# A change to a kernel

A Trainium2 kernel in Tile. Each change is traced through the code before it is run; then its result is given, and at the end why.

## The inputs

From the reference program:

~~~python
D_MODEL = 1024
BATCH = 1
SEQ = 256
DEPTH = 2
SGU_CHUNK = 128
SGU_GROUPS = 4
SGU_WIDTH = 512
SGU_GROUP_W = SGU_WIDTH // SGU_GROUPS
SSM_WIDTH = 512
SSM_GROUP = 16
SSM_GROUPS = SSM_WIDTH // SSM_GROUP
SSM_STATE = 64
DT_MIN = 0.001
DT_MAX = 0.1
ATT_HEADS = 8
HEAD_DIM = 64
ATT_WIDTH = ATT_HEADS * HEAD_DIM
MOBA_BLOCK = 256
MOBA_TOPK = 3
Q_CHUNK = 128
N_BRANCH = 3
IN_COLS = 2 * SGU_WIDTH + SSM_WIDTH + 3 * ATT_WIDTH + N_BRANCH * D_MODEL
D_FF = -(-8 * D_MODEL // (3 * 256)) * 256
DN_ALPHA = (2 * DEPTH) ** 0.25
DN_BETA = (8 * DEPTH) ** -0.25
LN_EPS = 1e-5
NEG_INF = -1e30
DEPTH_2 = 1
CTX_LEN = 256
GRID_W = 64
H_M = 8
D_HM = 64
W_M = H_M * D_HM
H_R = 8
D_HR = 64
W_R = H_R * D_HR
MIX_W = W_M + W_R
W_LORA = 64
A_LORA = 64
G_LORA = 128
CONV_K = 3
CONV_CH = 2 * W_M + 3 * W_R
SECTION_WIDTHS = (W_M, W_M, W_R, W_R, W_R, W_M, W_M, 4 * H_M, W_LORA, W_LORA, A_LORA, G_LORA)
IN_COLS_2 = sum(SECTION_WIDTHS)
CHUNK = 64
N_GROUPS = 4
E_PER_GROUP = 8
def setup_inputs(seed=0):
    out = dict(first_inputs(seed))
    for name, value in second_inputs(seed + 1).items():
        if name != "x":
            out[name + "_2"] = value
    return out
def setup_inputs(seed=0):
    import zlib
    import numpy as np
    out = dict(_drawn_inputs(seed))
    spreads = {}
    factors = {'sgu_ln_g': 5.478,
     'sgu_ln_b': 7.02,
     'sgu_b': 4.491,
     'ssm_lambda_re': 64.0,
     'ssm_lambda_im': 28.896,
     'ssm_log_dt': 27.24,
     'ssm_b_re': 37.44,
     'ssm_b_im': 35.856,
     'ssm_c_re': 23.56,
     'ssm_c_im': 30.296,
     'glu_b': 25.149,
     'm_bias_i_2': 3.523,
     'm_norm_w_2': 3.095,
     'r_kk_2': 35.754,
     'r_ka_2': 3.331,
     'r_norm_w_2': 3.056,
     'r_norm_b_2': 14.485,
     'ln2_b_2': 2.823,
     'rt_g_b_2': 4.578,
     'rt_e_b_2': 12.711}
    for name, (base, spread) in spreads.items():
        noise = np.random.default_rng([zlib.crc32(name.encode()), seed]).standard_normal(out[name].shape)
        drawn = base * np.exp(spread * noise) if base else spread * noise
        out[name] = jnp.asarray(drawn.astype(out[name].dtype))
    for name, factor in factors.items():
        out[name] = (out[name] * factor).astype(out[name].dtype)
    return out
~~~

## The kernel

This version passes the check below. Parts that the changes do not touch are left out, as marked.

~~~python
import math
from contextlib import ExitStack, contextmanager
import concourse.bass as bass
import concourse.tile as tile
from concourse import mybir
from concourse._compat import with_exitstack
F32 = mybir.dt.float32
F32R = mybir.dt.float32r
BF16 = mybir.dt.bfloat16
I32 = mybir.dt.int32
AF = mybir.ActivationFunctionType
# ... lines 12 to 17 stand in the diff
RSQRT_MAGIC = float(0x5F3759DF)
GELU_C = math.sqrt(2.0 / math.pi)
def bc(ap, n):
    return ap.unsqueeze(len(ap.shape)).to_broadcast(list(ap.shape) + [n])
def f32(ap):
    return ap.bitcast(F32)
class Kern:
    def __init__(self, ctx, tc):
# ... lines 26 to 28 left out
        self.sp = ctx.enter_context(tc.tile_pool(name="small", bufs=2, reuse_waits="tile"))
# ... lines 30 to 44 left out
    def raws(self, n):
        self.n += 1
        with self.tc.tile_pool(name=f"raw{self.n}", bufs=1, reuse_waits="tile") as self.wp:
# ... lines 48 to 50 left out
    def parts(self, n):
        self.n += 1
        with self.tc.tile_pool(name=f"parts{self.n}", bufs=1, reuse_waits="tile") as self.hp:
# ... lines 54 to 56 left out
    def banks(self, **n):
        self.n += 1
        with self.tc.tile_pool(name=f"psum{self.n}", bufs=1, space=bass.MemoryType.PSUM, reuse_waits="tile") as self.pp:
# ... lines 60 to 68 left out
    def step(self, gen, tags, rate):
        old, self.tags = self.tags, tags
        alive = all([next(gen, self) is not self for _ in range(rate)])
# ... lines 72 to 75 left out
    def run(self, gen):
        for _ in gen:
            self.tick()
    def finish(self, gen):
        for o in self.others:
            if o[0] is gen:
                while self.step(*o):
                    pass
        self.others = [o for o in self.others if o[0] is not gen]
    def mm(self, out, lhsT, rhs, start=True, stop=True):
# ... lines 86 to 94 left out
    def ts(self, out, a, s1, op0, s2=None, op1=None):
        if op1 is None:
            self.nc.vector.tensor_scalar(out=out, in0=a, scalar1=s1, scalar2=None, op0=op0)
        else:
            self.nc.vector.tensor_scalar(out=out, in0=a, scalar1=s1, scalar2=s2, op0=op0, op1=op1)
# ... lines 100 to 103 left out
    def split(self, hi, lo, src, scale=None):
        if scale is None:
# ... lines 106 to 115 left out
        raw = self.wp.tile([P, a, b], F32, tag="raw", name=f"raw{self.n}", bufs=self.RAW)
# ... lines 117 to 122 left out
            hi.append(self.hp.tile([P, g, b], F32R, tag="whi", name=f"whi{self.n}_{i}", bufs=2 * self.HL))
# ... lines 124 to 129 left out
    def mm3(self, out, lh, ll, rh, rl, start, stop):
        self.mm(out, lh, rh, start=start, stop=False)
        self.mm(out, lh, rl, start=False, stop=False)
        self.mm(out, ll, rh, start=False, stop=stop)
    def proj_T(self, w, x, evac, tag="acc"):
# ... lines 135 to 153 left out
    def proj_N(self, w, x, evac, tag="acc"):
# ... lines 155 to 157 left out
        for c in range(N // 512):
            ps = [self.psum(tag=tag) for _ in range(2)]
            for kh in range(kc):
                hi, lo = self.load_w(w[kh * 512:(kh + 1) * 512, c * 512:(c + 1) * 512]
                                     .rearrange("(k p) c -> p k c", p=P), 4, 512)
                for k in range(4):
                    kk = kh * 4 + k
                    for h in range(2):
                        ts_ = slice(h * P, h * P + P)
                        o = ps[h]
                        ah, al = self.col(xh, kk)[:, ts_], self.col(xl, kk)[:, ts_]
                        self.mm(o, ah, hi(k), start=kk == 0, stop=False)
                        self.mm(o, ah, lo(k), start=False, stop=False)
                        self.mm(o, al, hi(k), start=False, stop=kk == kc * 4 - 1)
# ... lines 172 to 188 left out
        at, starts = 0, []
# ... lines 190 to 202 left out
    def ln_stats(self, x, width, eps, name):
# ... lines 204 to 210 left out
        rs = self.sp.tile([P, 2], F32, tag="ln_rs", name=f"rs_{name}")
# ... lines 212 to 214 left out
        for i in range(3):
            self.stt(t, y, a, y, ALU.mult, ALU.mult)
            self.stt(y if i < 2 else rs[:, 0:1], t, 1.5, y, ALU.add, ALU.mult)
        self.stt(rs[:, 1:2], mv[:, 0:1], -1.0, rs[:, 0:1], ALU.mult, ALU.mult)
        return mv, rs
    def bcast_row(self, out, row):
        self.nc.sync.dma_start(out, row.unsqueeze(0).to_broadcast([P, row.shape[0]]))
# ... lines 222 to 230 left out
class Residual:
    def __init__(self, kk, x_old, alpha, name, xp):
        self.kk, self.x_old, self.alpha, self.name, self.xp = kk, x_old, alpha, name, xp
        self.x = x_old
    def add(self, h, c, ps):
        s = slice(c * 512, (c + 1) * 512)
        self.kk.stt(self.x[:, h, s], self.x_old[:, h, s], self.alpha, ps, ALU.mult, ALU.add)
# ... lines 238 to 241 left out
    def norm(self, eps):
        kk = self.kk
        self.xn = self.xp.tile([P, 2, D], F32, tag="xn", name=f"xn_{self.name}", bufs=1)
        for h in range(2):
            _, rs = kk.ln_stats(self.x[:, h], D, eps, f"{self.name}{h}")
            kk.act(self.xn[:, h], self.x[:, h], AF.Identity, scale=rs[:, 0:1], bias=rs[:, 1:2])
        return self.xn
    def affine(self):
        kk = self.kk
# ... lines 251 to 254 left out
def to_T(kk, xn, gT, bT, name, xp):
# ... lines 256 to 258 left out
    for b in range(4):
# ... lines 260 to 266 left out
        if gT is None:
# ... lines 268 to 274 left out
class Block1:
# ... lines 276 to 280 left out
    EPS = 1e-5
    def __init__(self, kk, a, xp, half):
        self.kk, self.a, self.xp, self.half = kk, a, xp, half
# ... lines 284 to 287 left out
        nd_i = kk.wp.tile([P, 384], I32, tag="raw", name="nd_i", bufs=kk.RAW)
# ... lines 289 to 292 left out
        for at, n, base in ((0, P, 0), (P, T, P)):
# ... lines 294 to 308 left out
        nc.vector.tensor_reduce(out=self.odd[:, 1:2], in_=b16[:, 0:4], axis=AX.X, op=ALU.add)
        kk.ts(self.odd[:, 0:1], self.odd[:, 1:2], -1.0, ALU.mult, 1.0, ALU.add)
    def load(self, l, dma):
        kk, a, sp = self.kk, self.a, self.xp
        raw = sp.tile([96, P], F32, tag="s5raw", name=f"s5raw{l}", bufs=1)
# ... lines 314 to 319 left out
        for i, n in enumerate(("ssm_b_re", "ssm_b_im")):
# ... lines 321 to 323 left out
        for i, n in enumerate(("ssm_c_re", "ssm_c_im")):
            dma(cc[:, i], a[n][l].rearrange("(q g) h p -> (g h) q p", q=4))
        self.loaded = (raw, dtr, bb, cc)
    def s5_params(self, l):
        kk, a = self.kk, self.a
        nc, sp = kk.nc, self.mp
        raw, dtr, bb, cc = self.loaded
# ... lines 331 to 337 left out
        dt, th, r, s1, c1, cr, ci, m, t0, t1, are, t2, lre, lim = (w[:, i] for i in range(14))
# ... lines 339 to 354 left out
        kk.act(t0, th, AF.Sin, scale=0.5)
# ... lines 356 to 383 left out
        tmp = sp.tile([P, 16, 8], F32, tag="s5tmp", name=f"s5tmp{l}", bufs=1)
        for tab, n, at in ((small, 4, 1), (big, 3, 5)):
            nc.vector.memset(tab[:, 0, :, 0:1], 1.0)
            nc.vector.memset(tab[:, 1, :, 0:1], 0.0)
            for i in range(n):
# ... lines 389 to 391 left out
                C2, S2, tm = tab[:, 0, :, v:2 * v], tab[:, 1, :, v:2 * v], tmp[:, :, 0:v]
# ... lines 393 to 429 left out
    def s5_quartet(self, l, q, pr, u, y, dcol):
        kk = self.kk
# ... lines 432 to 473 left out
        bg = [bc(pr["big"][:, i, j4], 16) for i in range(2)]
        kk.tt(v4(cos), bg[0], sm[0])
        kk.tt(v4(t0), bg[1], sm[1])
        kk.tt(cos, cos, t0, ALU.subtract)
        yield
        kk.tt(v4(sin), bg[0], sm[1])
        kk.tt(v4(t0), bg[1], sm[0])
# ... lines 481 to 512 left out
        for j in range(4):
            s = slice(32 * j, 32 * j + 32)
            for i, h in enumerate((hr, hi)):
# ... lines 516 to 523 left out
        kk = self.kk
        th = self.a4("th", (P, 8, T), tag="th", bufs=1)
        return th, kk.proj_T(w, xT, lambda m, ps: kk.act(th[:, m], ps, AF.Tanh, scale=0.5))
    def branch(self, w, th, br, merged, first):
        kk = self.kk
# ... lines 529 to 534 left out
        kk.run(kk.proj_T(w, br, ev))
    def br_tiles(self, n):
        return (self.a4(f"brh{n}", dt=F32R, tag="brh", bufs=1), self.a4(f"brl{n}", dt=F32R, tag="brl", bufs=1))
    def attention(self, l, qT, kz, v, br):
        kk = self.kk
        nc, sp = kk.nc, self.mp
        for b in range(4):
# ... lines 542 to 544 left out
            for i in range(2):
# ... lines 546 to 550 left out
                for hf, s in ((0, slice(0, P)), (1, slice(P, 384))):
                    c = 2 * i + hf
                    nc.vector.tensor_reduce(out=st[:, 0, c:c + 1], in_=sc[:, i, s], axis=AX.X, op=ALU.max)
# ... lines 554 to 578 left out
    def sgu(self, l, u, v, br):
        kk, a = self.kk, self.a
# ... lines 581 to 583 left out
        bs, wT = (cs[:, i].rearrange("p (g t) -> p g t", g=4) for i in (2, 3))
        kk.bcast_row(g, a["sgu_ln_g"][l])
        kk.bcast_row(b, a["sgu_ln_b"][l])
        kk.gp(bs, a["sgu_b"][l].unsqueeze(0).to_broadcast([P, 4, P]))
# ... lines 588 to 593 left out
        for n in range(2):
            _, rs = kk.ln_stats(v[:, n], 512, self.EPS, f"sgu{l}{n}")
            kk.ts(v[:, n], v[:, n], rs[:, 0:1], ALU.mult, rs[:, 1:2], ALU.add)
# ... lines 597 to 599 left out
        for i in range(2):
# ... lines 601 to 606 left out
            kk.tt(m, ps.rearrange("p (g n t) -> p g n t", g=2, n=2),
                  bs[:, 2 * i:2 * i + 2].unsqueeze(2).to_broadcast([P, 2, 2, P]), ALU.add)
# ... lines 609 to 612 left out
    def s5(self, l, pr, u, y, vec, at_d):
        kk = self.kk
        for q in range(4):
            yield from self.s5_quartet(l, q, pr, u[:, q], y[:, q], vec[:, at_d + q:at_d + q + 1])
# ... lines 617 to 619 left out
        kk, a = self.kk, self.a
# ... lines 621 to 631 left out
    BG = {"mm": "bg", "acc": "bg", "pu": "bg"}
    def vectors(self, l):
        a = self.a
        return self.kk.vec_load([a[n][l] for n in ("ln1_g", "ln1_b", "ln2_g", "ln2_b", "ssm_d", "glu_b")], f"b1_{l}")
    def mixer(self, l, xT, vec, at):
        kk, a, xp = self.kk, self.a, self.xp
        nc = kk.nc
        w_in = a["w_in"][l]
        with kk.tc.tile_pool(name=f"mix{l}", bufs=1, reuse_waits="tile") as mp:
# ... lines 641 to 643 left out
            kk.run(kk.proj_T(w_in[:, 1024:1536], xT, lambda m, ps: nc.scalar.copy(
# ... lines 645 to 648 left out
            kk.run(kk.proj_T(w_in[:, 1536:2048], xT, lambda m, ps: kk.act(qT[:, m], ps, AF.Copy, scale=0.125)))
# ... lines 650 to 653 left out
            kk.run(kk.proj_T(w_in[:, 2048:2560], xT, ev_k))
            v = self.a4("v", (P, 2, 512))
            kk.run(kk.proj_N(w_in[:, 2560:3072], xT, lambda h, c, ps: nc.scalar.copy(v[:, h], ps)))
# ... lines 657 to 659 left out
            kk.run(g)
# ... lines 661 to 664 left out
            kk.run(kk.proj_T(w_in[:, 0:512], xT, lambda m, ps: kk.gelu(u[:, m], ps, [P, T], mp)))
            vs = self.a4("sv", (P, 2, 512))
            kk.run(kk.proj_N(w_in[:, 512:1024], xT, lambda h, c, ps: kk.gelu(vs[:, h], ps, [P, 512], mp)))
# ... lines 668 to 670 left out
            kk.run(g)
# ... lines 672 to 678 left out
            kk.run(self.glu(l, y, br, vec, at[5]))
            kk.run(g)
# ... lines 681 to 686 left out
    def rest(self, l, x, mix, vec, at, beside, rate):
        kk, a, xp = self.kk, self.a, self.xp
        with kk.tc.tile_pool(name=f"ffn{l}", bufs=1, reuse_waits="tile") as fp:
# ... lines 690 to 692 left out
            kk.run(kk.proj_N(a["w_out"][l], mix, res.add))
# ... lines 694 to 704 left out
    def ffn(self, l, xT, old, res, fp):
        kk, a = self.kk, self.a
        w1, w3, w2 = a["ffn_w1"][l], a["ffn_w3"][l], a["ffn_w2"][l]
        xh, xl = xT
        acc = [[kk.psum(tag="acc") for _ in range(2)] for _ in range(2)]
# ... lines 710 to 729 left out
        def down(c, hh, hl):
            hi, lo = kk.load_w(w2[c * 256:(c + 1) * 256].rearrange("(k p) c -> p k c", p=P), 2, 1024)
            for k in range(2):
                for h in range(2):
                    ts_ = slice(h * P, h * P + P)
                    for c2 in range(2):
                        o = acc[h][c2]
# ... lines 737 to 750 left out
class Block2:
# ... lines 752 to 755 left out
    EPS = 1e-6
# ... lines 757 to 762 left out
    def __init__(self, kk, a, half):
        self.kk, self.a, self.half = kk, a, half
        self.dp = kk.ctx.enter_context(kk.tc.tile_pool(name="dram", bufs=1, space=bass.MemoryType.DRAM))
        cp = kk.cp
        self.have = set()
# ... lines 768 to 773 left out
    def consts(self):
        kk, a = self.kk, self.a
# ... lines 776 to 794 left out
        nc.vector.tensor_reduce(out=self.eye16, in_=kk.ident.rearrange("p (b j) -> p j b", j=16), axis=AX.X, op=ALU.add)
# ... lines 796 to 799 left out
        for d in range(2):
            t = cp.tile([P, 2, 64], F32, name=f"mt{d}_{v}")
# ... lines 802 to 828 left out
    def gate_consts(self):
        kk, a = self.kk, self.a
# ... lines 831 to 842 left out
        for d in range(2):
            for j, n in enumerate(("m_bias_i_2", "m_bias_f_2")):
                nc.sync.dma_start(self.gbias[32 * d:32 * d + 8, j:j + 1], a[n][0, d].unsqueeze(1))
    def t_(self, pool, name, shape, dt=F32, tag=None, bufs=1):
        self.kk.n += 1
        return pool.tile(list(shape), dt, tag=tag or name, name=f"{name}{self.kk.n}", bufs=bufs)
    def ada(self, j0, j1):
        kk, a, cp = self.kk, self.a, self.kk.cp
        nc = kk.nc
        w, b = a["w_ada_2"][0], a["b_ada_2"][0]
        with kk.tc.tile_pool(name=f"ada{j0}", bufs=1, reuse_waits="tile") as ap, kk.const(ap):
# ... lines 854 to 869 left out
            for j in range(j0, j1):
                s, h = j // 2, j % 2
                ps = kk.psum(tag="acc")
                for kh in range(2):
                    kk.n += 1
                    raw = kk.wp.tile([P, 4, 512], F32, tag="raw", name=f"raw{kk.n}", bufs=kk.RAW)
# ... lines 876 to 882 left out
                tmp = self.t_(ap, "ada_tmp", [P, 512])
                nc.scalar.copy(tmp, ps)
                if s not in (2, 5):
                    ps = kk.psum()
                    for q in range(4):
                        kk.tr(ps[:, q * P:(q + 1) * P], tmp[:, q * P:(q + 1) * P])
                    nc.vector.tensor_reduce(
                        out=self.modT[:, s, 4 * h:4 * h + 4],
                        in_=ps.rearrange("p (q g r) -> p q r g", q=4, g=4)[:, :, 0:2], axis=AX.X, op=ALU.add)
# ... lines 892 to 898 stand in the diff
                yield
            for s in range(j0 // 2, j1 // 2):
                if s not in (2, 5):
                    i = 8 * s - 4 * j0
                    kk.stt(self.modT[:, s], self.modT[:, s], 1.0 if s in (1, 4) else 0.0, bc(bT[:, i:i + 8], 2),
                           ALU.add, ALU.add)
    def mod_cols(self, which, pool):
# ... lines 906 to 909 left out
    def taps_load(self):
        kk = self.kk
# ... lines 912 to 914 left out
        return [kk.vec_load([w], f"cw{i}_{kk.n}") for i, w in enumerate((cw[0:n0], cw[n0:9 * self.CONV_CH]))]
# ... lines 916 to 922 left out
        kk, a = self.kk, self.a
# ... lines 924 to 927 left out
    def small_done(self, loaded, lat):
        kk, a = self.kk, self.a
# ... lines 930 to 934 left out
        if lat:
            self.gB = self.t_(kk.cp, "gB", [P, 512])
            nc.sync.dma_start(self.gB, a["r_gB_2"][0])
        v, at = kk.vec_done(loaded)
        self.v = {n: v[:, s:s + 4] for n, s in zip(("w00", "w01", "a0", "kk", "ka", "bonus", "gw", "gb", "mw"), at)}
        sc = self.t_(kk.cp, "rsc", [P, 5, 4])
        for j, n in enumerate(("w00", "w01", "a0")):
# ... lines 942 to 947 left out
    def conv(self, out, src, blk, grid):
        kk = self.kk
        R, W = (4, 64) if grid else (1, 256)
        o = out.rearrange("p (r w) -> p r w", r=R)
        s = src.rearrange("p (r w) -> p r w", r=R)
        kk.act(out, src, AF.Copy, scale=self.tap(1, 1, blk))
        for i in range(3) if grid else (1,):
            for j in range(3):
# ... lines 956 to 959 left out
                c0, c1 = max(0, -dj), W - max(0, dj)
                kk.stt(o[:, r0:r1, c0:c1], s[:, r0 + di:r1 + di, c0 + dj:c1 + dj], self.tap(i, j, blk),
                       o[:, r0:r1, c0:c1], ALU.mult, ALU.add)
    def conv_proj(self, out, w, xT, blk0, grid, pool, then=None):
        kk = self.kk
        def ev(m, ps):
            t = self.t_(pool, "cv_in", [P, T], bufs=3)
            kk.nc.scalar.copy(t, ps)
            o = out[:, m] if then is None else self.t_(pool, "cv_out", [P, T], bufs=2)
            self.conv(o, t, blk0 + m, grid)
            if then is not None:
                then(m, o)
        yield from kk.proj_T(w, xT, ev)
    def silu(self, x, scale, pool):
        kk = self.kk
        t = self.t_(pool, "silu_t", [P, T], bufs=2)
        kk.act(t, x, AF.Tanh, scale=0.5)
        kk.stt(t, t, 1.0, x, ALU.add, ALU.mult)
        kk.act(t, t, AF.Copy, scale=0.5 * scale)
        return t
    def tail(self, seg, xT, pool, mp, lat):
        kk, a = self.kk, self.a
# ... lines 982 to 984 left out
        nw = 4 if lat else 3
        banks = [kk.psum(tag="acc") for _ in range(2)]
        ps = [banks[i // 2][:, (i % 2) * T:(i % 2) * T + T] for i in range(nw)]
# ... lines 988 to 1002 left out
        if lat:
# ... lines 1004 to 1016 left out
        kk.act(t, t, AF.Exp, scale=-1.0)
        kk.act(t, t, AF.Ln, bias=1.0)
# ... lines 1019 to 1031 left out
        kk = self.kk
        ps = kk.psum()
        for h in range(2):
            kk.tr(ps[:, h * 64:h * 64 + 64], rows[:, h * P:(h + 1) * P])
        t = self.t_(pool, name, [P, 2, 64])
        kk.nc.vector.tensor_copy(t, ps[:, 0:P].rearrange("p (h r) -> p h r", h=2))
        return t
    def v_aug(self, v, w, xT):
        kk = self.kk
# ... lines 1041 to 1047 stand in the diff
        kha = self.t_(pool, "rw_kha", [P, 4, T])
        kmod = self.t_(pool, "rw_kmod", [P, 4, T])
        ss = kk.psum()
        for b in range(4):
            kap = self.t_(tp, "rw_kap", [P, T], tag="lw")
# ... lines 1053 to 1061 stand in the diff
            kk.stt(t_, t_, -0.5, a_, ALU.mult, ALU.mult)
            kk.stt(r_, t_, 1.5, r_, ALU.add, ALU.mult)
        for b in range(4):
            ps = kk.psum()
            kk.mm(ps[:, 0:T], self.hselT[:, b], r_)
            kk.mm(ps[:, T:2 * T], self.aB[:, b * P:(b + 1) * P], seg["la"])
            av = self.t_(tp, "rw_a", [P, T], tag="cum")
            kk.act(av, ps[:, T:2 * T], AF.Tanh, scale=0.5, bias=self.v["a0h"][:, b:b + 1])
            kk.ts(av, av, 0.5, ALU.mult, 0.5, ALU.add)
            km = self.t_(tp, "rw_km", [P, T], tag="ef")
            kk.ts(km, av, self.v["ka"][:, b:b + 1], ALU.mult, self.v["1-ka"][:, b:b + 1], ALU.add)
            kk.tt(kmod[:, b], km, rk[:, b])
            kk.stt(rk[:, b], rk[:, b], self.v["-kk"][:, b:b + 1], ps[:, 0:T], ALU.mult, ALU.mult)
            kk.stt(kha[:, b], rk[:, b], -1.0, av, ALU.mult, ALU.mult)
            yield
        seg["kha"], seg["kmod"] = kha, kmod
        vz = self.t_(pool, "rw_vz", [P, 4, 4, P])
        for b in range(4):
            ps = kk.psum()
            for h in range(2):
                kk.tr(ps[:, h * P:(h + 1) * P], seg["rv"][:, b, h * P:(h + 1) * P])
            for c in range(4):
                o = 64 * (c % 2)
                nc.scalar.copy(vz[64:128, b, c], ps[o:o + 64, (c // 2) * P:(c // 2 + 1) * P])
            yield
        seg["vz"] = vz
    def lanes(self, work):
        kk, i = self.kk, 0
        while work:
# ... lines 1091 to 1103 stand in the diff
        work, n = [], len(bs)
        N16 = t("N16", [P, n, 4, 16])
        R16 = t("R16", [P, n, 4, 16])
        c4 = lambda x: x.rearrange("p (c t) -> p c t", c=4)
        for bi, b in enumerate(bs):
            ps = kk.psum()
            kk.mm(ps[:, 0:T], self.wB[64 * d:64 * d + 64, b * P:(b + 1) * P], seg["tw"][64 * d:64 * d + 64])
            lw = short("lw", [P, T])
            kk.act(lw, ps[:, 0:T], AF.Tanh, scale=0.5, bias=self.v[f"w0{d}h"][:, b:b + 1])
            kk.ts(lw, lw, -0.5 * self.DECAY, ALU.mult, -0.5 * self.DECAY, ALU.add)
            c = short("cum", [P, T])
            rv = (lambda x: x) if d == 0 else (lambda x: x[:, ::-1])
            nc.vector.tensor_tensor_scan(out=rv(c), data0=rv(self.reset[d]), data1=rv(lw), initial=0.0,
                                         op0=ALU.mult, op1=ALU.add)
            kk.tt(lw, c, lw, ALU.subtract)
            kk.act(lw, lw, AF.Exp)
            ef = short("ef", [P, T])
            kk.tt(c4(ef), c4(c)[:, :, end:end + 1].to_broadcast([P, 4, 64]), c4(c), ALU.subtract)
# ... lines 1122 to 1128 stand in the diff
            rl = None
            if lat:
                ep = short("ep", [P, T], "lw")
                kk.act(ep, c, AF.Exp)
                rl = t("RL", [P, 4, 2, 64], n)
                kk.tt(ep, seg["rr"][:, b], ep)
                for h in range(2):
                    kk.act(rl[:, :, h], c4(ep), AF.Copy, scale=self.half[:, h:h + 1])
# ... lines 1137 to 1139 left out
            for j, key in enumerate(("kha", "kmod")):
                kk.tt(bk[:, :, j], c4(seg[key][:, b]), c4(c))
                kk.tt(bt[:, :, j], c4(seg[key][:, b]), c4(ef))
            btT = t("BTT", [P, 4, P], n)
# ... lines 1144 to 1147 left out
            mt = t("MT", [P, 4, 2, P] if lat else [P, 4, 2, 64], n)
            msk = self.mt_mask[d]
            for q in range(2):
                ps = kk.psum()
                w = P if lat else 64
                pv = ps[:, 0:4 * w].rearrange("p (c h t) -> p c h t", c=2, h=2)
                for c_ in range(2):
                    lhs = bk[:, 2 * q + c_].rearrange("p a b -> p (a b)")
                    kk.mm(pv[:, c_, :, 0:64], lhs, al[:, 2 * q + c_])
                    if lat:
                        kk.mm(pv[:, c_, :, 64:128], lhs, rl[:, 2 * q + c_])
                mv = mt[:, 2 * q:2 * q + 2].rearrange("p c h t -> p (c h) t")
                kk.tt(mv, ps[:, 0:4 * w].rearrange("p (x t) -> p x t", x=4),
                      msk.rearrange("p a b -> p (a b)")[:, 0:w].unsqueeze(1).to_broadcast([P, 4, w]))
            lt = t("LT", [P, 4, 64], n)
            for h in range(2):
                nc.vector.tensor_copy(lt[64 * h:64 * h + 64], mt[0:64, :, h, 0:64])
            n16 = short("n16t", [P, 4, 4, 16], "lw")
            kk.tt(n16, lt.rearrange("p c (b j) -> p c b j", j=16),
                  self.bm4.unsqueeze(1).unsqueeze(3).to_broadcast([P, 4, 4, 16]))
            nc.vector.tensor_reduce(out=N16[:, bi], in_=n16.rearrange("p c b j -> p c j b"), axis=AX.X, op=ALU.add)
            work.append((b, al, rl, btT, mt, lt, pc))
            yield
        Rv = R16.rearrange("p b c j -> p (b c) j")
        Nv = N16.rearrange("p b c j -> p (b c) j")
        nc.vector.tensor_copy(Rv, self.eye16.unsqueeze(1).to_broadcast([P, 4 * n, 16]))
        for i in (range(15, 0, -1) if d == 0 else range(0, 15)):
            j = slice(i, 16) if d == 0 else slice(0, i + 1)
            B = t("Bsh", [P, 4 * n, 16])[:, :, j]
            nc.vector.stream_shuffle(out=B, in_=Rv[:, :, j], mask=[i] * 16 + [16 + i] * 16)
            kk.tt(B, B, Nv[:, :, i:i + 1].to_broadcast(list(B.shape)))
# ... lines 1179 to 1187 stand in the diff
        S = self.S[d][:, b]
        t = lambda name, shape, tag=None: self.t_(pool, name, shape, tag=tag)
        flat = lambda x: x.rearrange("p c t -> p (c t)")
        C = range(4)
        def four(f):
            ps = kk.psum()
            for c in C:
                f(c, ps[:, c * P:(c + 1) * P])
            return ps
        RB = t("RB", [P, 4, P])
        kk.tt(RB.rearrange("p c (b j) -> p c b j", j=16), R16.unsqueeze(2).to_broadcast([P, 4, 8, 16]),
              self.bd16.rearrange("p (b j) -> p b j", j=16).unsqueeze(1).to_broadcast([P, 4, 8, 16]))
        LB = []
        for m in (self.m32, self.m64):
            LB.append(t("LB", [P, 4, P]))
            kk.tt(LB[-1].rearrange("p c (h t) -> p c h t", h=2), lt.unsqueeze(2).to_broadcast([P, 4, 2, 64]),
                  m.rearrange("p (h t) -> p h t", h=2).unsqueeze(1).to_broadcast([P, 4, 2, 64]))
        T16 = t("T16", [P, 4, P])
        ps = four(lambda c, o: kk.tr(o, RB[:, c]))
        nc.scalar.copy(flat(T16), ps)
        X = t("X", [P, 4, P])
        ps = four(lambda c, o: kk.mm(o, LB[0][:, c], T16[:, c]))
        nc.scalar.copy(flat(X), ps)
        ps = four(lambda c, o: kk.mm(o, X[:, c], RB[:, c]))
        kk.tt(flat(RB), flat(RB), ps, ALU.add)
        yield
        T16 = t("T16", [P, 4, P])
        ps = four(lambda c, o: kk.tr(o, RB[:, c]))
        nc.scalar.copy(flat(T16), ps)
        X2 = t("X", [P, 4, P])
        ps = four(lambda c, o: kk.mm(o, LB[1][:, c], T16[:, c]))
        nc.scalar.copy(flat(X2), ps)
        ps = four(lambda c, o: kk.mm(o, X2[:, c], RB[:, c]))
        kk.tt(flat(RB), flat(RB), ps, ALU.add)
        yield
        AB = t("AB", [P, 4, P], "X")
        ps = four(lambda c, o: kk.tr(o, al[:, c].rearrange("p h t -> p (h t)")))
        nc.scalar.copy(flat(AB), ps)
        GT = t("GT", [P, 4, P], "LB")
        ps = four(lambda c, o: kk.mm(o, AB[:, c], RB[:, c]))
# ... lines 1228 to 1234 stand in the diff
                kk.mm(ps[64 * h:64 * h + 64, c * 64:c * 64 + 64], mt[64:128, c, h, 0:64], vz[64:128, c, 64 * h:64 * h + 64])
        nc.scalar.copy(flat(W), ps[:, 0:256])
# ... lines 1237 to 1243 stand in the diff
        order = list(C if d == 0 else reversed(C))
        SS = t("SS", [P, 4, 64], "T16")
        nc.scalar.copy(SS[:, 0], S)
        st = [SS[:, i] for i in range(4)] + [S]
        for i, c in enumerate(order):
            pu = kk.psum(tag="pu")
            for h in range(2):
                kk.mm(pu[0:64, hs[h]], RB[:, c, hs[h]], W[:, c], start=h == 0, stop=False)
            for h in range(2):
                kk.mm(pu[0:64, hs[h]], GT[:, c, hs[h]], st[i], start=False, stop=h == 1)
            nc.scalar.copy(UV[0:64, c], pu[0:64, 0:P])
            pS = kk.psum(tag="pu")
            for h in range(2):
                kk.mm(pS[hs[h], 0:64], BTT[:, c, hs[h]], UV[:, c, hs[h]])
            kk.stt(st[i + 1], st[i], pc[:, c:c + 1], pS[:, 0:64], ALU.mult, ALU.add)
            yield
        if y is not None:
            py = kk.psum(tag="py")
            for i, c in enumerate(order):
                o = 64 * (c % 2)
                for h in range(2):
                    yo = py[o:o + 64, (c // 2) * P + 64 * h:(c // 2) * P + 64 * h + 64]
                    kk.mm(yo, rl[:, c, h], st[i], start=True, stop=False)
                    kk.mm(yo, mt[:, c, h, 64:128], UV[:, c, hs[h]], start=False, stop=True)
            yb = y[:, :, b * P:(b + 1) * P]
            pv = py[:, 0:T].rearrange("p (f e) -> p f e", f=2)
# ... lines 1270 to 1274 left out
    def headnorm(self, x, eps, pool):
        kk = self.kk
        nc = kk.nc
        for hf in range(2):
            xv = x[:, hf].rearrange("p (h d) -> p h d", d=64)
            st = self.t_(pool, "hn_st", [P, 3, 8], bufs=2)
            nc.vector.tensor_reduce(out=st[:, 0], in_=xv, axis=AX.X, op=ALU.add)
# ... lines 1282 to 1285 left out
            nc.vector.tensor_reduce(out=st[:, 1], in_=sq.rearrange("p (h d) -> p h d", d=64), axis=AX.X, op=ALU.add)
# ... lines 1287 to 1289 left out
    def context(self):
        kk, a = self.kk, self.a
# ... lines 1292 to 1296 left out
        with kk.tc.tile_pool(name="ctx_m", bufs=1, reuse_waits="tile") as mp:
# ... lines 1298 to 1302 left out
            for h in range(2):
                _, rs = kk.ln_stats(x[:, h], D, self.EPS, f"ctx{h}")
                kk.ts(x[:, h], x[:, h], rs[:, 0:1], ALU.mult, rs[:, 1:2], ALU.add)
            yield from self.ada(0, 4)
# ... lines 1307 to 1312 left out
            yield from self.tail(seg, xT, mp, mp, False)
# ... lines 1314 to 1320 left out
            yield from self.conv_proj(None, w[:, 512:1024], xT, 4, False, mp, ev_k)
            yield from self.conv_proj(seg["rk"], w[:, 1536:2048], xT, 12, False, mp)
            yield from self.conv_proj(seg["rv"], w[:, 2048:2560], xT, 16, False, mp)
# ... lines 1324 to 1326 left out
            yield from self.v_aug(va, w[:, 2560:3072], xT)
            A = self.t_(mp, "c_A", [64, 3])
            nc.vector.tensor_reduce(out=A[:, 0:1], in_=seg["a"], axis=AX.X, op=ALU.max)
# ... lines 1330 to 1355 left out
    def context_rw(self, d):
        kk, a = self.kk, self.a
        nc = kk.nc
        with kk.tc.tile_pool(name="ctx_r", bufs=1, reuse_waits="tile") as rp:
            small = self.small_load()
            seg = {}
            for n, w in self.wait.items():
                seg[n] = self.t_(rp, f"c_{n}", [P, 4, T] if n[0] == "r" else list(w.shape))
                nc.sync.dma_start(seg[n].rearrange("p a t -> p (a t)") if n[0] == "r" else seg[n], w)
            self.consts()
# ... lines 1366 to 1374 stand in the diff
        rows = self.t_(pool, "ml_rows", [P, 3, T])
        nc.vector.memset(rows[64:128], 0.0)
        M, lint, em = (rows[0:64, i] for i in range(3))
        av, b = seg["a"], seg["b"]
        self.scan(M, av, av, self.mctx, ALU.max, ALU.max)
        kk.tt(em, b, M, ALU.add)
        kk.act(em, em, AF.Exp, scale=-1.0)
# ... lines 1382 to 1385 left out
        for bp in range(4):
# ... lines 1387 to 1392 left out
            for d in range(2):
# ... lines 1394 to 1406 left out
                for i in range(2):
# ... lines 1408 to 1426 left out
                    for th in range(2):
                        use = [s for s in (0, 1) if rng[s][0] <= th * P < rng[s][1]]
                        for n, s in enumerate(use):
# ... lines 1430 to 1447 left out
    def lat_in(self, x, seg, mix, mp, pool):
        kk, a = self.kk, self.a
# ... lines 1450 to 1453 left out
        for h in range(2):
            _, rs = kk.ln_stats(x[:, h], D, self.EPS, f"lat{h}")
            kk.ts(xn[:, h], x[:, h], rs[:, 0:1], ALU.mult, rs[:, 1:2], ALU.add)
        scale, shift = self.mod_cols(0, mp)
        xT = to_T(kk, xn, scale, shift, "lat", mp)
        kk.run(self.tail(seg, xT, pool, mp, True))
# ... lines 1460 to 1462 left out
        kk.run(self.conv_proj(None, w[:, 0:512], xT, 0, True, mp, ev_q))
# ... lines 1464 to 1468 left out
        kk.run(self.conv_proj(None, w[:, 512:1024], xT, 4, True, mp, ev_k))
        va = t("l_va", [P, 2, self.H, 65])
        kk.run(self.v_aug(va, w[:, 2560:3072], xT))
        hm = t("l_hm", [P, 2, 512])
        ml = kk.beside(self.mlstm(seg, qT, kz, va, hm, mp), {"qk": "bg", "po": "mm"}, 3)
        kk.run(self.conv_proj(seg["rk"], w[:, 1536:2048], xT, 12, True, mp))
        kk.run(self.conv_proj(seg["rv"], w[:, 2048:2560], xT, 16, True, mp))
        kk.run(self.conv_proj(seg["rr"], w[:, 1024:1536], xT, 8, True, mp))
# ... lines 1477 to 1480 left out
        kk.run(kk.proj_T(w[:, 3072:3584], xT, ev_mo))
# ... lines 1482 to 1490 left out
    def mixer(self, x):
        kk, a = self.kk, self.a
        nc = kk.nc
        with kk.tc.tile_pool(name="lat", bufs=1, reuse_waits="tile") as pool:
            seg = {}
            y = self.t_(pool, "l_y", [P, 2, 512])
            for n in ("rk", "rv", "rr"):
                seg[n] = self.t_(pool, f"l_{n}", [P, 4, T])
            mix = [self.t_(pool, f"mix_m{i}", [P, 4, T], F32R) for i in range(2)]
            with kk.raws(3), kk.parts(2), kk.tc.tile_pool(name="lat_m", bufs=1, reuse_waits="tile", side="right") as mp:
                self.lat_in(x, seg, mix, mp, pool)
            with kk.raws(2):
# ... lines 1503 to 1512 stand in the diff
                        ps = kk.psum()
# ... lines 1514 to 1522 stand in the diff
                kk.bcast_row(g1, self.rows[2])
                self.headnorm(y, self.GN_EPS, op)
                mr = [self.t_(op, f"mix_r{i}", [P, 4, T], F32R) for i in range(2)]
                for b in range(4):
                    ps = kk.psum()
                    for h in range(2):
                        kk.tr(ps[:, h * P:(h + 1) * P], y[:, h, b * P:(b + 1) * P])
# ... lines 1530 to 1542 left out
                kk.run(kk.proj_N(a["w_out_2"][0], ([mix[0], mr[0]], [mix[1], mr[1]]), ev))
                res.norm(self.EPS)
                res.affine()
    def route(self, x, mp):
        kk, a = self.kk, self.a
# ... lines 1548 to 1558 left out
        with kk.tc.tile_pool(name="route", bufs=1, reuse_waits="tile") as pool:
# ... lines 1560 to 1566 left out
            row = t("r_row", [P, P + 1])
            nc.vector.tensor_copy(row, io_i[:, T:T + P + 1])
            pid = row[:, P:P + 1]
# ... lines 1570 to 1596 left out
            rs = []
            for h in range(2):
# ... lines 1599 to 1604 left out
                rs.append(kk.ln_stats(x[:, h], D, self.EPS, f"moe{h}")[1])
            for h in range(2):
                kk.act(xn[:, h], x[:, h], AF.Identity, scale=rs[h][:, 0:1], bias=rs[h][:, 1:2])
# ... lines 1608 to 1614 left out
            for h in range(2):
                kk.tr(ps[:, h * 64:h * 64 + 36], lgT[:, h * P:(h + 1) * P])
                kk.stt(lg[:, h], rsum, rs[h][:, 1:2], rb, ALU.mult, ALU.add)
            for h in range(2):
                kk.stt(lg[:, h], ps[:, h * 64:h * 64 + 36], rs[h][:, 0:1], lg[:, h], ALU.mult, ALU.add)
# ... lines 1620 to 1681 left out
            tmp = t("r_tmp", [P, 2, 2, 32])
            kk.tt(tmp, oh, rk[:, 0:2].unsqueeze(2).to_broadcast([P, 2, 2, 32]))
            nc.vector.tensor_reduce(out=sr[:, 0].rearrange("p (h k) -> p h k", h=2), in_=tmp, axis=AX.X, op=ALU.add)
            for i, n in ((1, 2), (2, 3)):
                kk.tt(tmp.rearrange("p h k e -> p (h k) e"), oh.rearrange("p h k e -> p (h k) e"),
                      nb[:, n:n + 1].to_broadcast([P, 4, 32]))
                nc.vector.tensor_reduce(out=sr[:, i].rearrange("p (h k) -> p h k", h=2), in_=tmp, axis=AX.X,
# ... lines 1689 to 1703 left out
            self.X = {}
# ... lines 1705 to 1724 left out
            for n in range(4):
                ohr, ohs = t("r_ohr", [P, P], bufs=2), t("r_ohs", [P, NT], bufs=2)
                kk.ts(ohr, row[:, 0:P], rank[:, n:n + 1], ALU.is_equal)
# ... lines 1728 to 1732 left out
        kk = self.kk
# ... lines 1734 to 1738 left out
        kk, a = self.kk, self.a
# ... lines 1740 to 1753 left out
        kk = self.kk
# ... lines 1755 to 1759 left out
    def next_w(self, w):
        kk = self.kk
        if not self.ahead:
            return kk.load_w(*w)
        raw, a, b = self.ahead.pop(0)
        if self.later:
            n = self.later.pop(0)
# ... lines 1767 to 1771 left out
    def gather(self, j, mp, sp, n=4):
        kk = self.kk
        t = lambda name, shape, dt=F32, bufs=1: self.t_(mp, name, shape, dt, bufs=bufs)
        at = t("m_at", [P, 4])
# ... lines 1776 to 1781 left out
        X = self.t_(sp, f"m_X{n}", [P, KD, n, 2, 64], F32R, bufs=min(n, 2))
        for k in range(KD):
            ps = kk.psum(tag="bg" if n > 1 or k % 2 else "mm")
            for i, xp in enumerate((self.xh, self.xl)):
# ... lines 1786 to 1789 left out
            if n == 1 and k % 2:
                kk.nc.vector.tensor_copy(X[:, k], pv[:, 0:n])
            else:
                kk.nc.scalar.copy(X[:, k], pv[:, 0:n])
            yield
        for i in range(n):
            self.X[j + i] = X[:, :, i]
    def slot_up(self, j, mp, X, between):
        kk = self.kk
        w = self.chunks(j)
        G = self.t_(mp, "m_G", [P, 2, 512])
        for n in range(2):
            ps = kk.psum()
            for q in range(2):
                hi, lo = self.next_w(next(w))
                for k in range(4):
                    d = 4 * q + k
                    xb = X[:, d].rearrange("p i r -> p (i r)")
                    if d < KD - 1:
                        kk.mm(ps, xb, hi(k), start=d == 0, stop=False)
                    kk.mm(ps[0:64], X[:, d, 0], lo(k), start=False, stop=False)
# ... lines 1811 to 1815 left out
    def slot_hidden(self, mp, G):
        kk = self.kk
        t = lambda name, shape, dt=F32, bufs=1: self.t_(mp, name, shape, dt, bufs=bufs)
        ps = kk.psum(tag="bg")
# ... lines 1820 to 1832 left out
        kk = self.kk
# ... lines 1834 to 1851 left out
    def slot_add(self, j, mp, Y, acc, start, stop):
        kk = self.kk
# ... lines 1854 to 1858 left out
        for h in range(2):
            for c in range(2):
                kk.mm(acc[2 * h + c], o[:, h * P:(h + 1) * P], Y[:, c * 512:(c + 1) * 512], start=start, stop=stop)
            yield
    def slots(self, j0, j1, mp, x):
        kk = self.kk
        acc = [kk.psum(tag="acc") for _ in range(4)]
# ... lines 1866 to 1872 left out
        for j in range(j0, j1 + 2):
            up, down, add = j < j1, j0 <= j - 1 < j1, j0 <= j - 2
            adds = self.slot_add(j - 2, mp, Y.pop(j - 2), acc, j - 2 == j0, j - 1 == j1) if add else iter(())
            if up:
                G, w[j] = self.slot_up(j, mp, self.X.pop(j), lambda n: next(adds, None))
# ... lines 1878 to 1884 left out
            for i, _ in enumerate(more):
# ... lines 1886 to 1889 left out
            if down:
                Y[j - 1] = self.slot_down(j - 1, mp, H.pop(j - 1), w.pop(j - 1))
            if up:
                H[j] = self.slot_hidden(mp, G)
        for h in range(2):
            for c in range(2):
                s = slice(c * 512, (c + 1) * 512)
                f = self.t_(mp, "m_G", [P, 2, 512])[:, 0]
                kk.tt(f, acc[2 * h + c], self.g2[:, s])
                kk.tt(x[:, h, s], x[:, h, s], f, ALU.add)
    def moe(self, x, out):
        kk, a = self.kk, self.a
        nc = kk.nc
        with kk.tc.tile_pool(name="moe", bufs=1, reuse_waits="tile") as mp:
            self.mp = mp
            self.route(x, mp)
            with kk.tc.tile_pool(name="slots", bufs=1, reuse_waits="tile") as sp:
# ... lines 1907 to 1918 left out
                for h in range(2):
                    y = x[:, h]
                    _, rs = kk.ln_stats(y, D, self.EPS, f"fin{h}")
                    kk.act(y, y, AF.Identity, scale=rs[:, 0:1], bias=rs[:, 1:2])
# ... lines 1923 to 1926 left out
def two_blocks_kernel(ctx, tc, *args):
    nc = tc.nc
    a, out = dict(zip(_INS, args)), args[-1]
    kk = Kern(ctx, tc)
# ... lines 1931 to 1939 left out
    early.enter_context(kk.banks(acc=4, mm=2, bg=2))
    kk.ep = early.enter_context(tc.tile_pool(name="early", bufs=1, reuse_waits="tile", side="right"))
    with kk.const(p2):
        b2 = Block2(kk, a, half)
    def beside(d):
        if d == 0:
            with tc.tile_pool(name="ctx_a", bufs=1, reuse_waits="tile") as cp, kk.const(cp):
                yield from b2.context()
        with tc.tile_pool(name="ctx_b", bufs=1, reuse_waits="tile") as cp, kk.const(cp):
            yield from b2.context_rw(d)
    with tc.tile_pool(name="one", bufs=1, reuse_waits="tile") as p1, kk.const(p1), kk.raws(3), kk.parts(2):
# ... lines 1951 to 1961 left out
    with tc.tile_pool(name="mixer", bufs=1, reuse_waits="tile") as p3, kk.const(p3):
# ... lines 1963 to 1968 left out
    with kk.raws(7), kk.parts(3), kk.banks(acc=4, mm=4):
        kk.tags = {"bg": "mm"}
# ... lines 1971 to 1979 left out
def kernel(**inputs):
# ... lines 1981 to 1983 left out
    from concourse import mybir as _mybir
    from concourse.bass_utils import run_bass_kernel_spmd as _run
# ... lines 1986 to 1991 left out
    for i, (shape, dtype) in enumerate(_OUTS):
# ... lines 1993 to 1998 left out
~~~

## The check

Each version is built for the chip and then run in the instruction-level simulator with its race detector on. The run must end, and the outputs must be finite and agree with the reference within bounds. A version can fail by a data race, a semaphore race, a deadlock, NaN or inf, wrong values, a read of memory that it has not written, or a refusal by the build. The simulator fills memory that was never written with NaN and refuses most reads of bytes that still belong to an earlier tile. Tile gives a tile its slot at its first write; tiles of one tag take their slots in the order in which the code first writes them, while other ready work may be reordered; a deadlock over slots is found when the kernel is built.

## Change 1, to the kernel above

~~~diff
--- before.py
+++ after.py
@@ -12,6 +12,7 @@
 ALU = mybir.AluOpType
 AX = mybir.AxisListType
 P = 128
+NP = 5
 T = 256
 D = 1024
 KD = D // P
@@ -892,7 +893,7 @@
                 if s >= 2:
                     ps = kk.psum()
                     kk.mm(ps[0:32], sel, tmp)
-                    row = self.t_(ap, "ada_row", [1, 512])
+                    row = self.t_(ap, "ada_row", [1, 512], tag="ada_tmp")
                     kk.gp(row, b[j * 512:(j + 1) * 512].unsqueeze(0))
                     kk.stt(row, ps[0:1], 1.0 if s == 4 else 0.0, row, ALU.add, ALU.add)
                     kk.gp(self.rows[s:s + 1, h * 512:(h + 1) * 512], row)
@@ -1041,7 +1042,7 @@
         kk.nc.vector.memset(v[:, :, :, 64:65], 1.0)
         yield from kk.proj_N(
             w, xT, lambda h, c, ps: kk.nc.scalar.copy(v[:, h, :, 0:64], ps.rearrange("p (h d) -> p h d", d=64)))
-    def rw_shared(self, seg, pool, tp):
+    def rw_shared(self, seg, pool, tp, tp2, rs):
         kk = self.kk
         nc = kk.nc
         rk = seg["rk"]
@@ -1053,9 +1054,8 @@
             kk.act(kap, rk[:, b], AF.Square, scale=self.v["kk"][:, b:b + 1])
             kk.mm(ss[0:8, 0:T], self.hsel[:, b], kap, start=b == 0, stop=b == 3)
         yield
-        rs = self.t_(tp, "rw_rs", [8, 3, T], tag="rw_rs")
-        kk.ts(rs[:, 0], ss[0:8, 0:T], 1e-24, ALU.max)
-        r_, a_, t_ = rs[:, 1], rs[:, 0], rs[:, 2]
+        r_, a_, t_ = (self.t_(tp2, f"rw_{n}", [8, T], tag=n) for n in rs)
+        kk.ts(a_, ss[0:8, 0:T], 1e-24, ALU.max)
         kk.ts(r_.bitcast(I32), a_.bitcast(I32), -0.5, ALU.mult, RSQRT_MAGIC, ALU.add)
         for _ in range(3):
             kk.tt(t_, r_, r_)
@@ -1091,13 +1091,31 @@
             work = [w for w in work if w[2] > i or kk.step(w[0], w[1], 1)]
             i += 1
             yield
-    def rw_lane(self, seg, jobs, pool, tmp, y=None):
-        for d, bs in jobs:
-            yield from self.rw_job(seg, d, bs, pool, tmp, y)
-    def rw_job(self, seg, d, bs, pool, tmp, y):
+    def rw_pipe(self, seg, preps, tmps, pools, y, banks):
+        ready, done = {}, set()
+        n = len(preps)
+        def before(p):
+            for j in range(p, 8, 2):
+                while j >= n and j - n not in done:
+                    yield
+                ready[j] = yield from self.rw_prep(seg, j % 2, (j // 2,), preps[j % n], tmps[p], True)
+        def after(i):
+            for j in (i, i + 4):
+                while j not in ready:
+                    yield
+                work, R16 = ready.pop(j)
+                yield from self.rw_pair(seg, j % 2, work[0][0], pools[i], preps[j % n], *work[0][1:], R16[:, 0], y, 1)
+                done.add(j)
+        tags = lambda b: {t: b for t in ("mm", "pu", "py")}
+        return self.lanes([(before(p), tags(banks[p]), 5 * p) for p in range(2)] +
+                          [(after(i), tags(banks[2 + i]), 0) for i in range(4)])
+    def rw_job(self, seg, d, bs, pool):
+        work, R16 = yield from self.rw_prep(seg, d, bs, pool, pool, False)
+        for i, x in enumerate(work):
+            yield from self.rw_pair(seg, d, x[0], pool, pool, *x[1:], R16[:, i], None, len(bs))
+    def rw_prep(self, seg, d, bs, pool, tmp, lat):
         kk = self.kk
         nc = kk.nc
-        lat = y is not None
         end = 63 if d == 0 else 0
         t = lambda name, shape, bufs=1: self.t_(pool, name, shape, bufs=bufs)
         short = lambda name, shape, tag=None: self.t_(tmp, name, shape, tag=tag)
@@ -1122,7 +1140,7 @@
             kk.act(ef, ef, AF.Exp)
             pc = t("PC", [P, 4], n)
             kk.act(pc, c4(c)[:, :, end], AF.Exp)
-            al = t("AL", [P, 4, 2, 64], n)
+            al = t("AL", [P, 4, P], n).rearrange("p c (h t) -> p c h t", h=2)
             kk.tt(lw, seg["rk"][:, b], lw)
             for h in range(2):
                 kk.act(al[:, :, h], c4(lw), AF.Copy, scale=self.half[:, h:h + 1])
@@ -1179,9 +1197,8 @@
             kk.tt(Rv[:, :, j], Rv[:, :, j], B, ALU.add)
             if i % 3 == 0:
                 yield
-        for i, x in enumerate(work):
-            yield from self.rw_pair(seg, d, x[0], pool, *x[1:], R16[:, i], y)
-    def rw_pair(self, seg, d, b, pool, al, rl, BTT, mt, lt, pc, R16, y):
+        return work, R16
+    def rw_pair(self, seg, d, b, pool, prep, al, rl, BTT, mt, lt, pc, R16, y, n):
         kk = self.kk
         nc = kk.nc
         lat = y is not None
@@ -1228,7 +1245,7 @@
         nc.scalar.copy(flat(GT), ps)
         yield
         vz = seg["vz"][:, b]
-        W = t("W", [P, 4, 64])
+        W = self.t_(prep, "W", [P, 4, 64], tag="LT", bufs=n)
         ps = kk.psum()
         for c in C:
             for h in range(2):
@@ -1237,7 +1254,7 @@
         if d == 0 and lat:
             UV = vz
         else:
-            UV = t("UV", [P, 4, P])
+            UV = self.t_(prep, "UV", [P, 4, P], tag="AL", bufs=n)
             nc.scalar.copy(UV[64:128], vz[64:128])
         yield
         hs = [slice(64 * h, 64 * h + 64) for h in range(2)]
@@ -1366,9 +1383,10 @@
             for _ in range(6):
                 yield
             self.small_done(small, False)
-            yield from self.rw_shared(seg, rp, rp)
+            yield from self.rw_shared(seg, rp, rp, rp, ("X", "T16", "RB"))
             nc.vector.memset(self.S[d], 0.0)
-            yield from self.rw_lane(seg, [(d, (0, 1)), (d, (2, 3))], rp, rp)
+            for bs in ((0, 1), (2, 3)):
+                yield from self.rw_job(seg, d, bs, rp)
     def mlstm(self, seg, qT, kz, va, hm, pool):
         kk = self.kk
         nc = kk.nc
@@ -1503,10 +1521,11 @@
                 with ExitStack() as st:
                     pool_ = lambda n: st.enter_context(kk.tc.tile_pool(name=n, bufs=1, reuse_waits="tile"))
                     rp, tmps, pools = pool_("lat_r"), [pool_(f"lat_s{i}") for i in range(2)], [pool_(f"lat_{i}") for i in range(4)]
+                    preps = [pool_(f"lat_p{i}") for i in range(NP)]
                     ada = kk.beside(self.ada(4, 12), {"acc": "bg", "mm": "bg"})
                     old, kk.tags = kk.tags, {"mm": "acc"}
                     p0 = tmps[0]
-                    kk.run(self.rw_shared(seg, rp, p0))
+                    kk.run(self.rw_shared(seg, rp, p0, tmps[1], ("ef", "cum", "lw")))
                     for b in range(4):
                         t = self.t_(p0, "bo_t", [P, T], tag="lw")
                         kk.stt(t, seg["rr"][:, b], self.v["bonus"][:, b:b + 1], seg["kmod"][:, b], ALU.mult, ALU.mult)
@@ -1514,9 +1533,7 @@
                         kk.mm(ps[:, 0:T], self.bd64, t)
                         kk.tt(seg["rv"][:, b], seg["rv"][:, b], ps[:, 0:T])
                     kk.tags = old
-                    kk.run(self.lanes([(self.rw_lane(seg, [(i % 2, (i // 2,)), (i % 2, (i // 2 + 2,))], pools[i], tmps[i // 2], y),
-                                        {t: ("acc", "acc", "mm", "bg")[i] for t in ("mm", "pu", "py")}, 5 * i)
-                                       for i in range(4)]))
+                    kk.run(self.rw_pipe(seg, preps, tmps, pools, y, ("bg", "bg", "acc", "acc", "acc", "mm")))
                     kk.finish(ada)
             with kk.tc.tile_pool(name="lat_o", bufs=1, reuse_waits="tile") as op, kk.raws(4), kk.parts(2):
                 g1 = self.t_(op, "g1", [P, D])
~~~

### Trace

1. The hunks, in order.
- `NP = 5` is added. It sets the number of `preps` pools.
- `ada_row` [1,512] moves to tag `ada_tmp`, one slot in pool `ap`.
- `rw_shared` gains `tp2, rs`. The [8,3,T] tile becomes three [8,T] tiles under given tags.
- `rw_lane` goes. `rw_pipe`, a smaller `rw_job`, and `rw_prep` returning `work, R16` take its place.
- `AL` is allocated as [P,4,P] and viewed as [P,4,2,64].
- `rw_pair` takes `prep` and `n`. `W` uses tag `LT` and `UV` uses tag `AL`, both in `prep`.
- `context_rw` passes tags `X`, `T16`, `RB` and loops over `rw_job`.
- `mixer` adds the `preps` pools, passes tags `ef`, `cum`, `lw` in `tmps[1]`, and runs `rw_pipe` on PSUM tags bg, bg, acc, acc, acc, mm.

2. `ada_row` on the slot of `ada_tmp`. Is `tmp` still needed when `row` is first written? Its readers are the four `kk.tr` and `kk.mm(ps[0:32], sel, tmp)`. All of them precede `kk.gp(row, ...)`, and the printed lines show no later reader before the `yield`. The DMA into `row` waits for that matmul, and the next trip's `nc.scalar.copy(tmp, ps)` waits for the DMA out of `row`. One tile is live at a time, so one slot suffices. The `stt` reads one PSUM operand and one SBUF operand, both from partition 0.

3. `rw_shared` in the latent part. `r_`, `a_`, `t_` take tags `ef`, `cum`, `lw` of `tmps[1]`. The loop over b uses `tp = tmps[0]` with tags lw, cum, ef, which is another pool. `bo_t` also sits in `p0 = tmps[0]`. `r_` is read by `kk.mm(ps[:, 0:T], self.hselT[:, b], r_)` through b=3, and `tmps[1]` is next used by `before(1)`, emitted afterwards. `a_` is written by `kk.ts(a_, ss[0:8, 0:T], ...)` before it is read. `r_` is written by the magic line before `kk.tt(t_, r_, r_)`, and `t_` is written there. All three start at partition 0, as the old slices did.

4. `rw_shared` in the context. Tags `X`, `T16`, `RB` live in `rp`. The working tiles use lw, cum and ef, so there is no clash. `rw_pair` asks for those tags only after `yield from self.rw_shared` ends, and [8,T] needs 1024 bytes against 2048 for [P,4,P]. This closes.

5. Arguments. The work tuple is `(b, al, rl, btT, mt, lt, pc)`. `rw_pair(seg, d, b, pool, prep, al, rl, BTT, mt, lt, pc, R16, y, n)` is called with `work[0][0], pools[i], preps[j % n], *work[0][1:], R16[:, 0], y, 1`, which matches in count and order. `rw_job` passes `pool, pool, *x[1:], R16[:, i], None, len(bs)`, which also matches. `lat` is True for the pipe and False for the context, as `y is not None` gave before.

6. `W` on tag `LT`. With n=1, `lt` is last read by the second `LB` tile's `kk.tt`, which stands before `W` in the code. Could that second `LB` write never run? Its slot is freed by the matmul on `LB[0]`, which reads only `T16` and `LB[0]`, neither of which depends on `W`. There is no cycle. In the context n=2: `lt0` and `lt1` fill two slots, `W` of pair 0 is the third tile and takes the slot of `lt0`, released by pair 0's own reads. Pair 1's `W` can take the slot of the first `W` or of `lt1`.

7. `UV` on tag `AL`. `al` is last read by the four transposes into `AB`, ahead of `nc.scalar.copy(UV[64:128], vz[64:128])`. Rows 0:64 of chunk c are written by the copy from `pu` before `kk.mm(pS..., BTT, UV[:, c, ...])` reads all 128 rows, so no old `al` bytes are read. For d=0 in the latent part `UV = vz`. That path writes only rows 0:64, and the d=1 job of the same b reads rows 64:128. The view of `AL` splits 128 contiguous elements into 2×64, and the merge back in `AB` is contiguous.

8. The pipe's slots. Jobs j and j+5 share a prep pool: 0/5, 1/6, 2/7. `while j >= n and j - n not in done` holds back emission of job 5 until pair 0 is emitted, and likewise 6 after 1 and 7 after 2. So `AL`, `RL`, `BTT`, `MT`, `LT`, `PC` and `R16` of the earlier job have all readers in the code before the new first write, and Tile adds the waits.

9. Does polling end, and does d=0 still precede d=1 on `y`? `rw_prep` yields once in the b loop. For d=0 it then yields at i=15,12,9,6,3, and for d=1 at 0,3,6,9,12. That is six yields. `rw_pair` has eight printed yields.
- Job 0 is ready at tick 6 and done at 14. Job 1 starts at 5, is ready at 11, done at 19.
- Job 2 is ready at 12, done 20. Job 3 is ready at 17, done 25. Job 4 is ready at 18, done 26.
- Job 5 starts at 17 (job 0 done at 14), is ready at 23, done 31.
- Job 6 waits for job 1, starts at 20, is ready at 26, done 34.
- Job 7 starts at 23 (job 2 done at 20), is ready at 29, done 37.

Polling ends. The pairs on one b finish 14/19, 20/25, 26/31, 34/37, so d=0 comes first each time. The lines that store to `y` are left out, but under either a copy-then-add or an add the old order is kept.

10. State. `S[d][:, b]` uses d=j%2 and b=j//2, distinct over the eight jobs, so all (d,b) pairs are covered once.

11. Shared temporaries. `before(0)` uses `tmps[0]` and `before(1)` uses `tmps[1]`. Each printed `lw`, `cum`, `ef` tile is consumed before the yield. The shuffle loop uses `Bsh`, in the prep pool, one tile per trip.

12. PSUM. bg has two banks, used by `before(0)`, `before(1)` and ada. Each printed prep tile is written and evacuated within one step, so even if ada holds one bank across steps the other circulates. Three pair lanes share four acc banks and one has two mm banks. Their `pu`, `py` and `four` tiles are evacuated within a step as far as printed. The two `pu` groups per head write different columns and only h=0 has `start=True`, as before.

13. Space. Old per lane: AL, RL, BTT 2048 each, MT 4096, LT 1024, N16, R16, Bsh 256 each, W 1024, UV 2048, and RB, LB, T16, X 8192. With PC that is about 23.3 KB, times four about 93 KB. New: five preps of about 12.0 KB plus four of 8.2 KB, about 93 KB. The old `rw_rs` 3072 bytes and `ada_row` 2048 bytes are also gone. Where `bk` and `bt` live is left out; a fifth copy of both would add 4096 bytes, less than those 5120. Growth is small.

14. Weighing. No fault has followed. The riskiest new access is the reuse of a prep pool by job j+5, closed by `j - n not in done`. Next is `UV` over `al`, closed by the transposes that come first. What remains is in unseen lines: the exact space and the store to `y`. The forecast is that the version passes.

Verdict before the run: it passes the check (chance of passing: 83 in 100).

### Result

The version passed the check.

## Why change 1 passed

A near version deadlocked:

~~~text
DeadlockException: Deadlock detected!
Tile R16659_5956 (needed by I-6110, InstTensorCopy from kernel.py::1191) is waiting for a slot of tag 'R16' of pool 'ctx_r' (bufs=1); all of that tag's slots are held by R16530_5148.
Tile rw_km508_4978 (needed by I-4979, InstTensorScalarPtr from kernel.py::100) is waiting for a slot of tag 'ef' of pool 'ctx_r' (bufs=1); all of that tag's slots are held by rw_ef503_4958.
Tile bg_512_4994 (needed by I-4995, InstMatmult from kernel.py::87) is waiting for a slot of tag 'bg' of pool 'psum1' (bufs=2); all of that tag's slots are held by bg_506_4972, bg_509_4983.
[cut]
~~~

From that version to this one:

~~~diff
--- before.py
+++ after.py
@@ -1043,5 +1043,5 @@
         yield from kk.proj_N(
             w, xT, lambda h, c, ps: kk.nc.scalar.copy(v[:, h, :, 0:64], ps.rearrange("p (h d) -> p h d", d=64)))
-    def rw_shared(self, seg, pool, tp, tp2):
+    def rw_shared(self, seg, pool, tp, tp2, rs):
         kk = self.kk
         nc = kk.nc
@@ -1055,5 +1055,5 @@
             kk.mm(ss[0:8, 0:T], self.hsel[:, b], kap, start=b == 0, stop=b == 3)
         yield
-        r_, a_, t_ = (self.t_(tp2, f"rw_{n}", [8, T], tag=n) for n in ("ef", "cum", "lw"))
+        r_, a_, t_ = (self.t_(tp2, f"rw_{n}", [8, T], tag=n) for n in rs)
         kk.ts(a_, ss[0:8, 0:T], 1e-24, ALU.max)
         kk.ts(r_.bitcast(I32), a_.bitcast(I32), -0.5, ALU.mult, RSQRT_MAGIC, ALU.add)
@@ -1384,5 +1384,5 @@
                 yield
             self.small_done(small, False)
-            yield from self.rw_shared(seg, rp, rp, rp)
+            yield from self.rw_shared(seg, rp, rp, rp, ("X", "T16", "RB"))
             nc.vector.memset(self.S[d], 0.0)
             for bs in ((0, 1), (2, 3)):
@@ -1526,5 +1526,5 @@
                     old, kk.tags = kk.tags, {"mm": "acc"}
                     p0 = tmps[0]
-                    kk.run(self.rw_shared(seg, rp, p0, tmps[1]))
+                    kk.run(self.rw_shared(seg, rp, p0, tmps[1], ("ef", "cum", "lw")))
                     for b in range(4):
                         t = self.t_(p0, "bo_t", [P, T], tag="lw")
~~~

The place most easily broken is the lifetime of `r_` in `rw_shared`. It is read by `kk.mm(ps[:, 0:T], self.hselT[:, b], r_)` on all four trips of b, while each trip also takes single-slot tiles on tags `cum` and `ef`.

In the near version the context passed `rp` as both `tp` and `tp2`, and `r_` used tag `ef`. The message shows the cycle. `rw_km508` waits for `ef`, held by `rw_ef503`, which is `r_`. By the name counter, `bg_506`, `bg_509` and `bg_512` are `ps` for b=0, 1 and 2. The third matmul, a reader of `r_`, waits for a bank. `bg_506` is freed only after the `stt` reading `ps[:, 0:T]`, and its operand `rk` must first be read by `kk.tt(kmod[:, b], km, rk[:, b])`, which needs `km`. The `R16` line is likely a consequence.

Here `("X", "T16", "RB")` in the context puts `r_` on a tag that nothing in `rw_shared` requests. In `mixer`, `("ef", "cum", "lw")` stays safe because `tmps[1]` is not `p0`. The deciding rule, from the message and the code: a one-slot tag cannot serve a new tile whose consumer must run before the old tile's last reader. The near version's build stopped, so it gave no program.

The trace in hindsight. The forecast was right. Step 4 decided it, with "The working tiles use lw, cum and ef, so there is no clash"; step 3 closed the `mixer` call by separate pools.

Step 13 is false: "times four about 93 KB". Old lanes took d from `i % 2`, and the two with d=0 set `UV = vz`, so they had no `UV` tile. The listed tiles come to 2 × 23312 + 2 × 21264 = 89152 bytes, against 5 × 12048 + 4 × 8192 = 93008 now: growth of 3856 bytes. With 4096 more for `bk` and `bt` that would pass the 5120 freed. The pass settles that space fits.

Steps 9, 12 and 13 leaned on left-out lines: the store to `y`, evacuations, and where `bk` and `bt` live. The pass settles these for the check; a chip is not run.

To carry over. When a tile that is read throughout a loop is moved onto a shared one-slot tag, check at every call site whether the loop requests that tag in the same pool before the tile's last read, and count the PSUM banks that could let the later reads run first.
